# A change to a kernel

A Trainium2 kernel in Tile. Each change is traced through the code before it is run; then its result is given, and at the end why.

## The inputs

From the reference program:

~~~python
D_MODEL = 1024
BATCH = 1
SEQ = 512
DEPTH = 2
GRID_W = 64
CTX_LEN = 256
HEAD_DIM = 64
NA_HEADS = 8
NA_WIN_H = 8
NA_WIN_W = 16
GQA_Q_HEADS = 8
GQA_KV_HEADS = 2
GQA_REP = GQA_Q_HEADS // GQA_KV_HEADS
NA_WIDTH = NA_HEADS * HEAD_DIM
GQA_Q_WIDTH = GQA_Q_HEADS * HEAD_DIM
GQA_KV_WIDTH = GQA_KV_HEADS * HEAD_DIM
IN_SIZES = (NA_WIDTH, NA_WIDTH, NA_WIDTH, GQA_Q_WIDTH, GQA_KV_WIDTH, GQA_KV_WIDTH, D_MODEL, D_MODEL)
IN_COLS = sum(IN_SIZES)
IN_SPLITS = tuple(int(v) for v in np.cumsum(IN_SIZES)[:-1])
D_FF = -(-(8 * D_MODEL) // (3 * 256)) * 256
Q_BLOCK = 128
ROPE_THETA = 10000.0
EPS = 1e-6
SCALE = HEAD_DIM ** -0.5
kernel_name = "hybrid_natten_gqa_prefix_dit"
_drawn_inputs = setup_inputs
def setup_inputs(seed: int = 0) -> dict:
    key = jax.random.key(seed)
    ks = jax.random.split(key, 18)
    f32 = jnp.float32
    nrm = lambda k, shp, sc: jax.random.normal(k, shp, f32) * sc
    return {
        "x": nrm(ks[0], (BATCH, SEQ, D_MODEL), 1.0),
        "c": nrm(ks[1], (BATCH, D_MODEL), 1.0),
        "ctx": nrm(ks[2], (BATCH, CTX_LEN, D_MODEL), 1.0),
        "c_ctx": nrm(ks[3], (D_MODEL,), 1.0),
        "w_mod": nrm(ks[4], (DEPTH, D_MODEL, 6 * D_MODEL), D_MODEL ** -0.5),
        "b_mod": nrm(ks[5], (DEPTH, 6 * D_MODEL), 0.01),
        "norm1": 1.0 + nrm(ks[6], (DEPTH, D_MODEL), 0.02),
        "w_in": nrm(ks[7], (DEPTH, D_MODEL, IN_COLS), D_MODEL ** -0.5),
        "na_rpb": nrm(ks[8], (DEPTH, NA_HEADS, 2 * NA_WIN_H - 1, 2 * NA_WIN_W - 1), 0.1),
        "q_gain": 1.0 + nrm(ks[9], (DEPTH, HEAD_DIM), 0.02),
        "k_gain": 1.0 + nrm(ks[10], (DEPTH, HEAD_DIM), 0.02),
        "w_pa": nrm(ks[11], (DEPTH, NA_WIDTH, D_MODEL), NA_WIDTH ** -0.5),
        "w_pb": nrm(ks[12], (DEPTH, GQA_Q_WIDTH, D_MODEL), GQA_Q_WIDTH ** -0.5),
        "w_o": nrm(ks[13], (DEPTH, D_MODEL, D_MODEL), D_MODEL ** -0.5),
        "norm2": 1.0 + nrm(ks[14], (DEPTH, D_MODEL), 0.02),
        "w_ffn_in": nrm(ks[15], (DEPTH, D_MODEL, 2 * D_FF), D_MODEL ** -0.5),
        "w_ffn_out": nrm(ks[16], (DEPTH, D_FF, D_MODEL), D_FF ** -0.5),
        "final_norm": 1.0 + nrm(ks[17], (D_MODEL,), 0.02),
    }
def setup_inputs(seed=0):
    import zlib
    import numpy as np
    out = dict(_drawn_inputs(seed))
    spreads = {}
    factors = {'b_mod': 2.969,
     'norm1': 8.0,
     'na_rpb': 8.0,
     'q_gain': 8.0,
     'k_gain': 8.0,
     'norm2': 2.89,
     'final_norm': 2.86}
    for name, (base, spread) in spreads.items():
        noise = np.random.default_rng([zlib.crc32(name.encode()), seed]).standard_normal(out[name].shape)
        drawn = base * np.exp(spread * noise) if base else spread * noise
        out[name] = __import__('jax').numpy.asarray(drawn.astype(out[name].dtype))
    for name, factor in factors.items():
        out[name] = (out[name] * factor).astype(out[name].dtype)
    return out
~~~

## The kernel

This version passes the check below. Parts that the changes do not touch are left out, as marked.

~~~python
from collections import deque
from contextlib import ExitStack
import numpy as np
import concourse.bass as bass
import concourse.bacc as bacc
import concourse.tile as tile
from concourse import mybir
from concourse.bass_utils import run_bass_kernel_spmd
F32 = mybir.dt.float32
F32R = mybir.dt.float32r
AF = mybir.ActivationFunctionType
ALU = mybir.AluOpType
AX = mybir.AxisListType
PSUM = bass.MemoryType.PSUM
DRAM = bass.MemoryType.DRAM
P = 128
D = 1024
KB = D // P
S = 512
CTX = 256
T = S + CTX
DEPTH = 2
HD = 64
GRID_W, GRID_H = 64, 8
WIN_W = 16
FF = 2816
FB = FF // P
CHUNK = 4
# ... lines 29 to 31 left out
BIG = 3.0e38
COLS = dict(nq=(0, 4), nk=(512, 4), gq=(1536, 4), gk=(2048, 1), gv=(2176, 1), ga=(2304, 8), gb=(3328, 8))
ORDER = ("gk", "gv", "gq", "nk", "nq", "ga", "gb")
BLOCK = {}
for _n in ORDER:
    for _j in range(COLS[_n][1]):
        BLOCK[_n, _j] = len(BLOCK)
NV0 = len(BLOCK)
# ... lines 40 to 46 stand in the diff
MODS = ((1, 1), (2, 2))
NORM = ((3.0, 3.9), (2.1, 3.6))
PLAN = [
    dict(fill=("nk0 nv0 nq0 gq1 gb0 gq2 gb1 gq3 gb2 gb3 nq1",
               "gb4 nk1 gb5 nq2 nk2 nv1 nq3 nk3 gb6 gb7"),
         early=0.9, reserve=8, hop=0.14, move=3.5, soon=0.5, keep=2,
         busy=12, ctx=0.0, vat=(1, 1), load=2, qt=2, rx=2, slow=(1.1, 1.2, 1)),
    dict(fill=("gq1 gb0 nq0 nv0 gq2 gb1 gq3 gb2 nq1 nk0 gb3",
               "nk1 nk2 nq2 nv1 nk3 gb4 nq3 gb5 gb6 gb7"),
         early=0.8, reserve=2, hop=0.2, move=3, soon=0, keep=2,
         busy=0, ctx=0, vat=(1, 1), load=2.5, qt=2, rx=1, slow=(1, 1, 1)),
# ... lines 58 to 61 left out
SAME = dict(v=0.22, a=0.0, g=0.0, p=0.0)
WARM = 0.8
PROD = 2.5
RATE = dict(a=(0.06, 0.00083, "a"), e=(0.28, 0.00083, "a"), v=(0.065, 0.00105, "v"), w=(0.065, 0.00058, "v"),
            g=(0.07, 0.00218, "g"), p=(0.0, 0.19, "g"))
def drain(steps):
    while True:
        try:
            next(steps)
        except StopIteration as e:
            return e.value
class Until:
    def __init__(self, t, all=False):
        self.t, self.all = t, all
class Filler:
    def __init__(self, steps, cost, slots, keep=0, lead=None):
        self.steps, self.cost, self.slots, self.keep = steps, cost, slots, keep
        self.lead = lead
        self.state = 0 if lead is None else 2
        self.wake = 0.0
class Line:
    def __init__(self):
        self.spans = []
    def take(self, t, cost):
# ... lines 86 to 95 left out
class Flow:
    def __init__(self, fillers, live, pace, hop, slow):
        self.clock = 0.0
        self.slow = slow
        self.hop = hop
        self.held = 0.0
        self.fillers = fillers
        self.live = live
        self.pace = pace
        self.spent = 0.0
        self.cur = None
        self.lines = {e: Line() for e in "avg"}
        self.rings = dict(g=[0.0] * 2, t=[0.0] * 3)
        self.free = 0.0
# ... lines 110 to 173 left out
    def rest(self, t):
        times = [f.wake for f in self.fillers if f.state == 2] + [self.held]
        self.clock = min([v for v in times if v > self.clock] + [t])
# ... lines 177 to 199 left out
class Ops:
    def __init__(self):
        self.ops = []
# ... lines 203 to 237 left out
class Item:
    def __init__(self, scores, width, turns, values, cost, done=None):
        self.scores, self.width, self.turns, self.values = scores, width, turns, values
        self.cost, self.done = cost, done
        self.start = self.at = self.turned = 0.0
# ... lines 243 to 247 left out
class Trunk:
    def __init__(self, tc, nc, dram):
        self.tc, self.nc, self.d = tc, nc, dram
        self.uid = 0
        self.turn = False
        self.ahead = {}
    def name(self, s):
        self.uid += 1
        return f"{s}{self.uid}"
    def slot(self, n, dt=F32, cols=T):
        return self.spool.tile([P, cols], dt, tag="s", name=self.name(n))
    def ps(self, tag, n="ps", cols=512):
        if tag not in self.pbufs:
            tag = "a" if tag == "g" else "t" if "t" in self.pbufs else "n"
        return self.psum[tag].tile([P, cols], F32, tag=tag, bufs=self.pbufs[tag], name=self.name(n))
    def raw(self, src, cols=D, pool=None):
        t = (pool or self.wpool).tile([P, cols], F32, tag="wr", name=self.name("wr"))
        if len(src.shape) == 3:
            self.nc.sync.dma_start(t[:].rearrange("p (j c) -> p j c", j=src.shape[0]), src.rearrange("j p c -> p j c"))
        else:
            self.nc.sync.dma_start(t, src)
        return t
    def weight(self, src, cols, eng=None):
        nc = self.nc
        raw = self.raw(src, cols)
        hi = self.wpool.tile([P, cols], F32R, tag="wh", name=self.name("wh"))
        nc.scalar.activation(hi, raw, AF.Copy)
        lo = self.wpool.tile([P, cols], F32R, tag="wl", name=self.name("wl"))
        (eng or nc.gpsimd).tensor_tensor(lo, raw, hi[:].bitcast(F32), op=ALU.subtract)
        if self.flow:
            self.go(("a", cols), ("v" if eng else "g", cols), at=self.flow.clock + self.plan["load"])
        return hi, lo
    def steps(self, ps, w, rhs, a, b, nk=KB, first=0):
        nc = self.nc
        whi, wlo = w
        rhi, rlo = rhs
        for k in range(nk):
            c = slice((first + k) * P, (first + k + 1) * P)
            for i, (u, v) in enumerate(((whi, rhi), (whi, rlo), (wlo, rhi))):
                nc.tensor.matmul(
                    ps[:, : b - a], u[:, c], v[k][:, a:b],
                    start=(k == 0 and i == 0), stop=(k == nk - 1 and i == 2),
                )
            yield 3 * (b - a) * COL
    def gemm(self, *args):
        drain(self.steps(*args))
    def halves(self, src, n, tag="s"):
        nc = self.nc
        hi, lo = self.slot("hi", F32R), self.slot("lo", F32R)
        nc.scalar.activation(hi[:, :n], src, AF.Copy)
        nc.gpsimd.tensor_tensor(lo[:, :n], src, hi[:, :n].bitcast(F32), op=ALU.subtract)
        return hi, lo
    def constants(self, pool):
        nc, d = self.nc, self.d
        def load(n, shape):
            t = pool.tile(shape, F32, name=n + "_sb")
            nc.sync.dma_start(t, d[n])
            return t
        self.ccol = load("ccol", [P, KB * 2])
        self.ident = load("ident", [P, P])
        self.silu(self.ccol, pool.tile([P, KB * 2], F32, name="silu_t"))
        self.bmod = load("bmod", [P, DEPTH, 48])
        self.norms = load("norms", [P, 2 * DEPTH + 1, KB])
        self.gain = load("gain", [P, 2 * DEPTH])
        self.cos, self.sin = [pool.tile([P, S], F32, name=n) for n in ("cos_sb", "sin_sb")]
        self.ones = pool.tile([P, 1], F32, name="ones")
        nc.vector.memset(self.ones, 1.0 / D)
        self.hones = pool.tile([P, 2], F32, name="hones")
        nc.vector.memset(self.hones, 0.0)
        nc.vector.memset(self.hones[0:HD, 0:1], 1.0 / HD)
        nc.vector.memset(self.hones[HD:P, 1:2], 1.0 / HD)
        self.expo = pool.tile([P, 16], F32, name="expo")
        nc.vector.memset(self.expo, -0.5)
        self.qgain = pool.tile([P, DEPTH], F32, name="qgain")
        nc.vector.tensor_scalar(self.qgain, self.gain[:, 0:DEPTH], QSCALE, None, op0=ALU.mult)
# ... lines 323 to 331 stand in the diff
    def silu(self, c, t):
        nc = self.nc
        nc.scalar.activation(t, c, AF.Tanh, scale=0.5)
        nc.vector.scalar_tensor_tensor(t, t, 1.0, c, op0=ALU.add, op1=ALU.mult)
        nc.vector.tensor_scalar(c, t, 0.5, None, op0=ALU.mult)
    def mod_one(self, l, n, crow):
        nc, d = self.nc, self.d
        w = self.raw(d["wmodT"][l * 48 + n])
        if l == 0 or n < 16:
            junk = self.wpool.tile([P, D], F32, tag="wh", name=self.name("junk"))
            nc.vector.tensor_tensor_reduce(
                junk, w, crow[:, 1], 1.0, 0.0, ALU.mult, ALU.add, self.mod[l][:, 1, n : n + 1])
        nc.vector.tensor_tensor_reduce(
            w, w, crow[:, 0], 1.0, 0.0, ALU.mult, ALU.add, self.mod[l][:, 0, n : n + 1])
    def mod_bias(self, l, lo, up):
        for s in range(2 if l == 0 or up <= 16 else 1):
            m = self.mod[l][:, s, lo:up]
            self.nc.vector.tensor_tensor(m, m, self.bmod[:, l, lo:up], op=ALU.add)
    def derive(self, l, i):
        nc = self.nc
        for s in range(2 if l == 0 or i == 0 else 1):
            o = 24 * i
            nc.vector.scalar_tensor_tensor(
                self.A[l][i][:, s], self.mod[l][:, s, o + 8 : o + 16], 1.0, self.norms[:, 2 * l + i],
                op0=ALU.add, op1=ALU.mult)
    def gates(self, l, i):
        for s in range(2 if l == 0 else 1):
            o = 24 * i + 16
            self.nc.vector.tensor_scalar(
                self.G[l][i][:, s], self.mod[l][:, s, o : o + 8], 0.5, None, op0=ALU.mult)
    def square(self, x, a, b, pool, acc):
        nc = self.nc
        n = b - a
        if acc is None:
# ... lines 366 to 372 left out
    def rstd(self, acc, n, pool, wait=False):
# ... lines 374 to 376 left out
        parts = acc if isinstance(acc, list) else [acc]
# ... lines 378 to 418 left out
    def start(self, h, pool, others):
# ... lines 420 to 424 left out
        crow, junk = row("crow", 2), row("junk", 3)
# ... lines 426 to 428 left out
        tiles, x, sqs, rb, raws = {}, [], [], {}, {}
        todo = Ops()
        add = todo.add
# ... lines 432 to 438 left out
        def unspread(i):
            half = i % 2
# ... lines 441 to 497 left out
        def modulate(k, s, eng):
            a, b = spans[s]
            scale, shift, u = self.A[0][0][:, s, k : k + 1], mod[:, s, k : k + 1], x[k][:, a:b]
# ... lines 501 to 507 left out
        def low(k, eng):
# ... lines 509 to 512 left out
        weights = [[], [], []]
        def wraw(i):
            weights[i].append(self.raw(d["win"][0, BLOCK[names[i]]]))
        def whigh(i):
            weights[i].append(self.wpool.tile([P, D], F32R, tag="wh", name=self.name("wh")))
            nc.scalar.activation(weights[i][1], weights[i][0], AF.Copy)
        def wlow(i, eng):
            weights[i].append(self.wpool.tile([P, D], F32R, tag="wl", name=self.name("wl")))
# ... lines 521 to 532 left out
        loaded, got, free, wdone, sums = [], {}, [], [], []
        products = 0
        last = None
        for what in FIRST.split():
            if what == "x":
# ... lines 538 to 540 left out
                last = add("v", 0.87, total, (k,), [last, sq], 1) if k else sq
                if k < KB - 1:
                    continue
                last = add("v", 0.08, eps, (), [add("p", 1.28, means, (), [last], 0)], 0)
                early = [
# ... lines 546 to 555 left out
            else:
                n, how = int(what[:-1]), what[-1]
                src = d["wmod0"][products] if how == "p" else d["wmodT"][n]
# ... lines 559 to 600 left out
        if "banks" not in tiles:
            tiles["banks"] = [self.ps("n", "mp") for _ in range(2)]
        return tiles["banks"][i % 2]
# ... lines 604 to 618 left out
    def load(self, l, what, j):
        if l == 0 and (what, j) in (("gk", 0), ("gv", 0), ("gq", 0)):
            return None
        return self.weight(self.d["win"][l, BLOCK[what, j]], D)
# ... lines 623 to 689 left out
    def gqa_v(self, l, h, spans, pool, out):
# ... lines 691 to 697 left out
        yield from self.project(w, h, spans, evac, early=1)
        for _ in range(2):
            out.append(self.slot("v", F32R))
        for a, b in spans:
# ... lines 702 to 705 left out
            src = tp[:, : b - a].rearrange("p (t v c) -> p v t c", v=2, c=HD)
# ... lines 707 to 883 left out
    def ctx_item(self, head, score, val, out, r, nr, v, pool, done):
        nc = self.nc
        ps_, pts = [], []
        def soft(s, at):
# ... lines 888 to 894 left out
            for b in range(2):
                c = slice(b * 256, (b + 1) * 256)
                scale = -1.0 if nr is None else nr[:, 8 + 2 * b + v : 9 + 2 * b + v]
# ... lines 898 to 939 left out
    def na_pair(self, head, q, k, val, bias, out, i, pool, done=None):
        nc = self.nc
        zs, pt = [], []
        def scores(s, b):
            if b < 3:
                parts = [(0, 256, P * b)]
            else:
                parts = [(0, P, P * b), (P, 256, 0)]
# ... lines 948 to 953 left out
        def soft(s, b, at):
# ... lines 955 to 964 left out
            free = self.go(("v", S), at=at)
# ... lines 966 to 1037 left out
    def mixing(self, l, h, last, at, todo):
# ... lines 1039 to 1044 left out
        whole = 3 * D * T // P * COL
        vals, qs, ya, yb, gates = {}, {}, {}, {}, []
# ... lines 1047 to 1049 left out
        with (
            tc.tile_pool(name=f"psG{l}", bufs=1, space=PSUM, reuse_waits="tile") as psg,
            tc.tile_pool(name=f"psS{l}", bufs=1, space=PSUM, reuse_waits="tile") as pss,
            tc.tile_pool(name=f"psT{l}", bufs=1, space=PSUM, reuse_waits="tile") as pst,
            tc.tile_pool(name=f"att{l}", bufs=1, reuse_waits="tile") as pool_,
        ):
# ... lines 1056 to 1067 left out
            first, second = [[named[w[:2]][int(w[2])] for w in part.split()] for part in plan["fill"]]
# ... lines 1069 to 1083 left out
                def tile():
                    if j not in tiles:
                        tiles[j] = self.slot("y")
                    return tiles[j]
# ... lines 1088 to 1151 left out
    def merge(self, l, h, ya, yd, gates, spans, pool, beside):
# ... lines 1153 to 1165 left out
        for br, (gname, y) in enumerate((("gb", yb), ("ga", ya))):
# ... lines 1167 to 1171 left out
            for j in range(KB):
                if br == 0 and j < len(gates):
                    t = gates[j]
                elif br == 1 and j < len(ahead):
# ... lines 1176 to 1179 left out
                w = self.weight(d["wp"][l, 1 - br, j], 512)
                for _ in range(MODS[br][j % 2]):
                    if beside:
                        beside.pop(0)()
                if br == 0:
                    mb.append(self.slot("mb"))
                else:
                    hi, lo = self.slot("mh", F32R), self.slot("ml", F32R)
                    merged[0].append(hi)
                    merged[1].append(lo)
                for a, b in spans:
                    pp = self.ps("a", "pp")[:, : b - a]
                    self.gemm(pp, w, yh, a, b, 4)
                    if br == 0:
                        nc.vector.scalar_tensor_tensor(mb[j][:, a:b], t[:, a:b], 1.0, pp, op0=ALU.add, op1=ALU.mult)
                    else:
                        nc.vector.scalar_tensor_tensor(t[:, a:b], t[:, a:b], 1.0, pp, op0=ALU.add, op1=ALU.mult)
                        nc.vector.tensor_tensor(t[:, a:b], t[:, a:b], mb[j][:, a:b], op=ALU.add)
                        nc.scalar.activation(hi[:, a:b], t[:, a:b], AF.Copy)
                        nc.vector.tensor_tensor(lo[:, a:b], t[:, a:b], hi[:, a:b].bitcast(F32), op=ALU.subtract)
        return merged
    def residual(self, l, i, ps, x, j, a, b):
        for f, u, s in kinds(a, b):
            self.nc.vector.scalar_tensor_tensor(
                x[j][:, f:u], ps[:, f - a : u - a], self.G[l][i][:, s, j : j + 1], x[j][:, f:u],
                op0=ALU.mult, op1=ALU.add)
    def out_proj_plain(self, l, merged, x, groups, pool, beside):
        h2 = ([], [])
# ... lines 1208 to 1232 stand in the diff
        right = {}
        for half in range(2):
# ... lines 1235 to 1241 stand in the diff
                self.gemm(ps, w, merged, a, b)
                self.residual(l, 0, ps, x, j, a, b)
                acc = self.square(x[j], a, b, pool, acc)
            if half == 0:
                self.mod_bias(l, 24, 40)
                self.derive(l, 1)
                rb = self.rstd(acc, nh, pool)
                for k in range(KB):
                    self.modulate_half(l, k, x, rb, 0, nh, hf)
                    right.setdefault(("B11", "B21")[k >= KB // 2], []).append(
                        self.cut(hf[k][:, :nh], nh, self.slot, self.nc.vector))
        return right, lambda pool: self.late(l, x, acc, nh, hf, right, pool)
    def late(self, l, x, acc, nh, hf, right, pool):
        nc = self.nc
        half = KB // 2
        yield NORM[l][0]
# ... lines 1258 to 1276 stand in the diff
        for a, b, s in kinds(o, o + nh):
            h = hf[k][:, a:b]
            nc.vector.scalar_tensor_tensor(
                h, x[k][:, a:b], self.A[l][1][:, s, k : k + 1], rb[:, a - o : b - o], op0=ALU.mult, op1=ALU.mult)
            nc.scalar.activation(h, h, AF.Identity, bias=self.mod[l][:, s, 24 + k : 25 + k])
    def cut(self, src, n, slot, low):
        t = slot("r", F32R)
        self.nc.scalar.activation(t[:, :n], src, AF.Copy)
        low.tensor_tensor(t[:, n : 2 * n], src, t[:, :n].bitcast(F32), op=ALU.subtract)
        return t[:, :n], t[:, n : 2 * n]
    def sums(self, one, two, nh, which):
        sub = lambda o, a, b: self.nc.vector.tensor_tensor(o, a, b, op=ALU.subtract)
        b11, b12, b21, b22 = one[:, :nh], one[:, nh : 2 * nh], two[:, :nh], two[:, nh : 2 * nh]
        for w in which.split():
            if w == "T1":
                sub(b11, b12, b11)
            elif w == "T3":
                sub(b12, b22, b12)
            elif w == "T2":
# ... lines 1296 to 1302 stand in the diff
            first = bank not in banks
            if first:
                banks[bank] = self.ps("a", "q" + bank)[:, :nh]
            whi, wlo = left.get(w)
            for k in range(kn):
                hi, lo = right[r][k]
                c = slice(k * P, (k + 1) * P)
                for i, (u, v) in enumerate(((whi, hi), (whi, lo), (wlo, hi))):
                    nc.tensor.matmul(
                        banks[bank], u[:, c], v, start=(first and k == 0 and i == 0), stop=(k == kn - 1 and i == 2),
                        skip_group_check=True)
            return 3 * kn * (nh * COL + FIX)
        def copy(bank):
            t = self.temp(nh)
            nc.scalar.activation(t, banks[bank], AF.Copy)
            return t
        yield mul("u", "A11", "B11")
# ... lines 1320 to 1358 stand in the diff
        self.fpool = pool
        raws, second = {}, {}
        late = late(pool)
        spans = groups
        def slot(f, n):
# ... lines 1364 to 1373 stand in the diff
            nc.scalar.activation(hi, src, AF.Copy)
            nc.vector.tensor_tensor(lo, src, hi[:].bitcast(F32), op=ALU.subtract)
            ph[0].append(hi)
# ... lines 1377 to 1409 stand in the diff
            acc = None
            for j in range(0, KB, 4):
                w = self.weight(d["wfo"][l, j : j + 4, :, c0 * P :], 4 * c * P)
                for i in range(4):
                    ps = self.ps("a", "po")[:, : b - a]
                    drain(self.steps(ps, w, second[chunk], a, b, c, i * c))
                    self.residual(l, 1, ps, x, j + i, a, b)
                    acc = self.square(x[j + i], a, b, pool, acc)
            done(acc, a, b)
    def ffn_plain(self, l, h2, late, x, spans, groups, done, pool, beside):
        nc, d = self.nc, self.d
        for c0, c in CHUNKS:
            ph = ([], [])
            weights, ts = {}, {}
            def part(f, up, a, b):
# ... lines 1425 to 1433 stand in the diff
                    else:
                        ts[f] = pool.tile([P, T], F32, tag="qt", name=self.name("t"))
                t = ts[f]
                ps = self.ps("a", "pf")[:, : b - a]
                yield from self.steps(ps, weights[f, up], h2, a, b)
                if not up:
                    nc.scalar.activation(t[:, a:b], ps, AF.Tanh, scale=0.5)
                    nc.vector.scalar_tensor_tensor(t[:, a:b], t[:, a:b], 1.0, ps, op0=ALU.add, op1=ALU.mult)
                else:
                    hi, lo = ph[0][f - c0], ph[1][f - c0]
                    nc.vector.tensor_tensor(t[:, a:b], t[:, a:b], ps, op=ALU.mult)
                    nc.scalar.activation(hi[:, a:b], t[:, a:b], AF.Copy)
                    nc.vector.tensor_tensor(lo[:, a:b], t[:, a:b], hi[:, a:b].bitcast(F32), op=ALU.subtract)
            first = c0
            if c0 == 0:
                first = 2
                clock, due = 0.0, next(late)
                with self.tc.manual_schedule(engines={mybir.EngineType.PE}):
                    for f, up, g in (
                        (0, 0, 0), (0, 1, 0), (1, 0, 0), (0, 0, 1), (0, 1, 1), (1, 0, 1), (1, 1, 0), (1, 1, 1)):
                        for cost in part(f, up, *groups[g]):
                            clock += cost
                            if due is not None and clock > due:
                                due = next(late, None)
            for f in range(first, c0 + c):
                for up in range(2):
                    for a, b in spans:
                        drain(part(f, up, a, b))
            end = c0 + c == FB
            if end:
                for a, b in groups:
                    acc = None
                    for j in range(0, KB, 2):
                        w = self.weight(d["wfo"][l, j : j + 2, :, c0 * P : (c0 + c) * P], 2 * c * P)
                        for i in range(2):
                            ps = self.ps("a", "po")[:, : b - a]
                            drain(self.steps(ps, w, ph, a, b, c, i * c))
# ... lines 1471 to 1485 left out
    def run(self):
# ... lines 1487 to 1489 left out
        with (
            tc.tile_pool(name="const", bufs=1) as cpool,
            tc.tile_pool(name="small", bufs=1) as small,
            tc.tile_pool(name="w", bufs=1) as wpool,
            tc.tile_pool(name="s", bufs=SLOTS) as self.spool,
            tc.tile_pool(name="dram", bufs=1, space=DRAM) as self.dpool,
        ):
            self.small = _Bufs(small, dict(hr=6))
            self.wpool = _Bufs(wpool, dict(wr=4, wh=3, wl=3))
            self.pbufs = dict(a=3, n=5)
            h = ([], [])
            with (
                tc.tile_pool(name="ps0n", bufs=1, space=PSUM, reuse_waits="tile") as psn,
                tc.tile_pool(name="ps0", bufs=1, space=PSUM, reuse_waits="tile") as psa,
                tc.tile_pool(name="n0", bufs=1, reuse_waits="tile") as pool_,
            ):
                self.psum = dict(n=psn, a=psa)
                pool = _Bufs(pool_, dict(rs=1, row=5, more=1, wr=5), dict(qt=self.spool))
                self.constants(cpool)
                at = Front()
                spare = _Bufs(None, {}, dict(qt=self.spool))
                todo = self.prologue(0, h, joint, spare, at)
                self.start(h, pool, todo)
            xd = [self.dpool.tile([P, S], F32, name=f"xd{k}") for k in range(KB)]
            for l in range(DEPTH):
                last = l == DEPTH - 1
                spans = joint[:1] if last else joint
                groups = [(0, 256), (256, 512)] if last else joint
                n = spans[-1][1]
                nh = n // 2
                ya, yd, gates = self.mixing(l, h, last, at, todo)
                self.pbufs = dict(a=6, n=2)
                with (
                    tc.tile_pool(name=f"psMn{l}", bufs=1, space=PSUM, reuse_waits="tile") as psn,
                    tc.tile_pool(name=f"psM{l}", bufs=1, space=PSUM, reuse_waits="tile") as psa,
                    ExitStack() as stack,
# ... lines 1526 to 1553 stand in the diff
                        pool = _Bufs(pool_, dict(own, rs=2), None if last else slots)
                        def following(acc, a, b):
                            if a < S:
                                for k in range(KB):
                                    nc.sync.dma_start(xd[k][:, a:b], x[k][:, a:b])
                            self.modulated(l + 1, 0, x, acc, a, b, h, pool)
                        def final(acc, a, b):
                            n = b - a
                            rb = self.rstd(acc, n, pool)
                            for k, up in ((0, 2), (2, 5), (5, 8)):
                                o = self.slot("o")[:, : (up - k) * n].rearrange("p (k c) -> p k c", c=n)
                                for i in range(up - k):
                                    nc.scalar.activation(
                                        o[:, i], x[k + i][:, a:b], AF.Copy,
                                        scale=self.norms[:, 2 * DEPTH, k + i : k + i + 1])
                                nc.vector.tensor_tensor(
                                    o, o, rb[:, :n].unsqueeze(1).to_broadcast([P, up - k, n]), op=ALU.mult)
                                nc.sync.dma_start(d["out"][k:up, :, a:b].rearrange("k p c -> p k c"), o)
                        if last:
                            self.ffn_plain(l, right, late(pool), x, spans, groups, final, pool, beside)
                        else:
                            self.ffn(l, right, late, x, spans, groups, nh, following, pool, beside)
                    if not last:
                        at = Front()
                        todo = self.prologue(l + 1, h, joint[:1], spare, at)
                        for g in todo:
                            next(g)
                        for g in todo:
                            reach(g)
# ... lines 1583 to 1615 stand in the diff
        self.u = self.ready = None
    def silu(self, part, ps, more):
        nc = self.t.nc
        s = self.t.temp(self.nh)
        nc.vector.tensor_tensor(s, ps, more, op=ALU.add)
        nc.scalar.activation(part, s, AF.Tanh, scale=0.5)
        nc.vector.scalar_tensor_tensor(part, part, 1.0, s, op0=ALU.add, op1=ALU.mult)
    def c11(self, ps, p1):
        r = self.raws[self.f] = self.t.slot("ph")
        self.lo, self.up = r[:, : self.nh], r[:, self.nh : 2 * self.nh]
        self.silu(self.lo, ps, p1)
    def c12(self, ps, u2):
        self.silu(self.up, ps, u2)
        self.both()
    def c22(self, ps, u3):
        self.u = self.t.temp(self.nh)
        self.t.nc.vector.tensor_tensor(self.u, ps, u3, op=ALU.add)
        self.both()
    def both(self):
        if self.ready:
            self.t.nc.vector.tensor_tensor(self.up, self.up, self.u, op=ALU.mult)
        self.ready = True
    def c21(self, ps):
        self.t.nc.vector.tensor_tensor(self.lo, self.lo, ps, op=ALU.mult)
    def done(self):
        self.ended(self.f)
def reach(g):
    while not isinstance(next(g), Until):
        pass
class Front:
    def __init__(self):
        self.kk, self.vv, self.gqs, self.keys = [], [], {}, {}
class _Bufs:
    def __init__(self, pool, bufs, other=None):
        self.pool, self.bufs, self.other = pool, bufs, other or {}
    def tile(self, shape, dt, tag=None, bufs=None, name=None):
        if tag in self.other:
            return self.other[tag].tile([P, T], dt, tag="s", name=name)
        return self.pool.tile(shape, dt, tag=tag, bufs=bufs or self.bufs[tag], name=name)
# ... lines 1655 to 1657 left out
def _constants():
    f = np.float32
    tok = _positions()
    half = HD // 2
# ... lines 1662 to 1672 left out
    return dict(cos=cos, sin=sin, ident=np.eye(P, dtype=f)), np.stack(inside, axis=1)
def _layout(a):
# ... lines 1675 to 1682 left out
    for l in range(DEPTH):
        parts = [blocks(w[l][:, COLS[n][0] : COLS[n][0] + P * COLS[n][1]]) for n in ORDER]
# ... lines 1685 to 1693 left out
    d = dict(
        x=x.T.reshape(KB, P, T),
        ccol=np.stack([a["c"][0], a["c_ctx"]]).reshape(2, KB, P).transpose(2, 1, 0).reshape(P, KB * 2),
        crow=np.stack([a["c"][0], a["c_ctx"]]),
# ... lines 1698 to 1705 left out
        wo=np.stack([blocks(a["w_o"][l]) for l in range(DEPTH)]),
        wfi=np.stack([blocks(fi[l]) for l in range(DEPTH)]),
        wfo=np.stack([blocks(a["w_ffn_out"][l]) for l in range(DEPTH)]),
# ... lines 1709 to 1713 left out
def kernel(**inputs):
    arrays = _layout({k: np.asarray(v) for k, v in inputs.items()})
    nc = bacc.Bacc("TRN2", target_bir_lowering=False, num_devices=1, dynamic_dma_scratch_size=32)
    dram = {k: nc.dram_tensor(k, v.shape, mybir.dt.from_np(v.dtype), kind="ExternalInput").ap() for k, v in arrays.items()}
    dram["out"] = nc.dram_tensor("out", (KB, P, S), F32, kind="ExternalOutput").ap()
# ... lines 1719 to 1725 left out
~~~

## The check

Each version is built for the chip and then run in the instruction-level simulator with its race detector on. The run must end, and the outputs must be finite and agree with the reference within bounds. A version can fail by a data race, a semaphore race, a deadlock, NaN or inf, wrong values, a read of memory that it has not written, or a refusal by the build. The simulator fills memory that was never written with NaN and refuses most reads of bytes that still belong to an earlier tile. Tile gives a tile its slot at its first write; tiles of one tag take their slots in the order in which the code first writes them, while other ready work may be reordered; a deadlock over slots is found when the kernel is built. The race detector takes semaphore waits and drains, with what follows from them, as order. Queue order serves between TensorE's matmuls and transposes, except in the row-tile case below; on another engine it does not order a compute instruction's write after an earlier compute instruction's read, whatever the distance. It also counts as data races, when nothing orders them, two engines on one PSUM bank and 32-partition quadrant, reads included; two matmuls from different row tiles of one tiling mode into one bank and quadrant; and two Pool instructions in which different Q7 cores both read or both write the same 16 partitions, the cores being counted from each operand's start partition. A wait on an engine's compute instruction covers its earlier compute instructions. Most reads of SBUF or PSUM bytes last written under another tensor's name are refused, padding included.

## Change 1, to the kernel above

~~~diff
--- before.py
+++ after.py
@@ -40,7 +40,8 @@
 COL = 0.216 / 512
 PASS = 0.109
 FIX = 0.0133
-EARLY, TEMPS = 3, 7
+EARLY, TEMPS = 2, 7
+FREE = 0.27, 0.42
 SLOTS = 45
 ATT_P, ATT_PT = 4, 8
 GA = 1
@@ -323,9 +324,9 @@
         self.mod = [pool.tile([P, 2, 48], F32, name=f"mod{l}") for l in range(DEPTH)]
         self.A = [[pool.tile([P, 2, KB], F32, name=f"A{l}_{i}") for i in range(2)] for l in range(DEPTH)]
         self.G = [[pool.tile([P, 2, KB], F32, name=f"G{l}_{i}") for i in range(2)] for l in range(DEPTH)]
-    def conditions(self, pool, count):
-        crow = pool.tile([P, count, D], F32, name=self.name("crow"))
-        for s in range(count):
+    def conditions(self, pool):
+        crow = pool.tile([P, 2, D], F32, name=self.name("crow"))
+        for s in range(2):
             self.nc.sync.dma_start(crow[:, s], self.d["crow"][s : s + 1].to_broadcast([P, D]))
             self.silu(crow[:, s], self.wpool.tile([P, D], F32, tag="wh", name=self.name("junk")))
         return crow
@@ -1208,25 +1209,22 @@
         for a, b in groups:
             acc = None
             for j in range(KB):
-                w = self.weight(self.d["wo"][l, j], D)
+                w = self.weight(self.d["wo"][l, j], D, self.nc.vector)
                 if beside:
                     beside.pop(0)()
                 ps = self.ps("a", "po")[:, : b - a]
                 self.gemm(ps, w, merged, a, b)
                 self.residual(l, 0, ps, x, j, a, b)
                 acc = self.square(x[j], a, b, pool, acc)
-            if a == 0:
-                self.mod_bias(l, 24, 40)
-                self.derive(l, 1)
             if b == groups[-1][1]:
                 return h2, lambda pool: self.norm(l, 1, x, acc, a, b, h2, pool)
             self.modulated(l, 1, x, acc, a, b, h2, pool)
-    def split(self, src, n, low=None):
+    def split(self, src, n):
         nc = self.nc
         self.turn = not self.turn
         t = self.wpool.tile([P, D], F32R, tag=("wh", "wl")[self.turn], name=self.name("w2"))
         nc.scalar.activation(t[:, :n], src, AF.Copy)
-        (low or nc.gpsimd).tensor_tensor(t[:, n : 2 * n], src, t[:, :n].bitcast(F32), op=ALU.subtract)
+        nc.vector.tensor_tensor(t[:, n : 2 * n], src, t[:, :n].bitcast(F32), op=ALU.subtract)
         return t[:, :n], t[:, n : 2 * n]
     def out_proj(self, l, merged, x, nh, pool, beside):
         hf = [self.slot("hf") for _ in range(KB)]
@@ -1235,7 +1233,7 @@
             a, b = half * nh, half * nh + nh
             acc = None
             for j in range(KB):
-                w = self.weight(self.d["wo"][l, j], D)
+                w = self.weight(self.d["wo"][l, j], D, self.nc.vector)
                 if beside:
                     beside.pop(0)()
                 ps = self.ps("a", "po")[:, :nh]
@@ -1258,19 +1256,24 @@
         st = self.rstd(acc, nh, pool, True)
         yield NORM[l][1]
         rb = self.spread(st, nh // P, pool)
-        for k in (*range(half, KB), *range(half)):
+        spare = lambda n, dt: pool.tile([P, T], dt, tag="ps", name=self.name(n))
+        for k in range(KB):
             self.modulate_half(l, k, x, rb, 1, nh, hf)
-            if k >= half:
-                right.setdefault("B22", []).append(self.cut(hf[k][:, nh : 2 * nh], nh, self.slot, nc.vector))
+            right.setdefault(("B12", "B22")[k >= half], []).append(
+                self.cut(hf[k][:, nh : 2 * nh], nh, spare if k < half else self.slot, nc.vector))
+        yield 0.0
         for k in range(half):
             self.sums(hf[k], hf[k + half], nh, "T1 T3 T2")
             right.setdefault("T2", []).append(self.cut(hf[k + half][:, nh : 2 * nh], nh, self.slot, nc.vector))
+            yield 0.0
         for k in range(half):
             right.setdefault("T1", []).append(self.cut(hf[k][:, :nh], nh, self.slot, nc.vector))
+            yield 0.0
         for k in range(half):
-            right.setdefault("T3", []).append(self.cut(hf[k][:, nh : 2 * nh], nh, self.slot, nc.gpsimd))
+            right.setdefault("T3", []).append(self.cut(hf[k][:, nh : 2 * nh], nh, self.slot, nc.vector))
             self.sums(hf[k], hf[k + half], nh, "T4")
             right.setdefault("T4", []).append(self.cut(hf[k + half][:, :nh], nh, self.slot, nc.vector))
+            yield 0.0
     def modulate_half(self, l, k, x, rb, half, nh, hf):
         nc = self.nc
         o = half * nh
@@ -1296,7 +1299,7 @@
                 sub(b22, b22, b11)
             else:
                 sub(b21, b21, b22)
-    def quad(self, left, right, kn, nh, take, early=False):
+    def quad(self, left, right, kn, nh, take):
         nc = self.nc
         banks = {}
         def mul(bank, w, r):
@@ -1320,39 +1323,33 @@
         p1 = copy("u")
         yield mul("c", "A12", "B21")
         take.c11(banks["c"], p1)
-        if early:
-            yield None
-            yield mul("v", "S4", "B22")
-            p3 = copy("v")
         yield mul("u", "S2", "T2")
         u2 = copy("u")
         yield mul("v", "S1", "T1")
-        if early:
-            take.c12(banks["v"], u2)
         yield mul("u", "S3", "T3")
         u3 = copy("u")
-        if early:
-            nc.vector.tensor_tensor(u3, u3, p3, op=ALU.subtract)
         take.c22(banks["v"], u3)
         yield None
         yield mul("u", "A22", "T4")
         take.c21(banks["u"])
-        if not early:
-            yield mul("v", "S4", "B22")
-            take.c12(banks["v"], u2)
+        yield mul("v", "S4", "B22")
+        take.c12(banks["v"], u2)
         take.done()
     def temp(self, nh):
         return self.fpool.tile([P, nh], F32, tag="tt", name=self.name("tt"))
+    def marked(self, steps, mark):
+        for v in steps:
+            yield v, mark
     def weave(self, quads):
         tail = ()
-        for q in quads:
+        for mark, q in quads:
             for n, v in enumerate(q):
                 if v is None:
                     break
-                yield v
+                yield v, mark
                 if n == 0:
                     yield from tail
-            tail = q
+            tail = self.marked(q, mark)
         yield from tail
     def ffn(self, l, right, late, x, spans, groups, nh, done, pool, beside):
         nc, d = self.nc, self.d
@@ -1364,10 +1361,26 @@
             return pool.tile([P, T], F32R, tag="ps", name=self.name(n)) if f % 2 else self.slot(n, F32R)
         def raw(f, up):
             return self.raw(d["wfi"][l, 2 * f + up], D)
-        def hidden(f, early=False):
-            load = lambda whole: [raw(f, up) for up in range(1 + (whole or not early))]
-            left = Quarters(self, load, D // 2, "A11 S1 A22")
-            return self.quad(left, right, KB // 2, nh, Hidden(self, f, nh, raws, ended), early)
+        def hidden(f):
+            left = Quarters(self, lambda: [raw(f, up) for up in range(2)], D // 2)
+            return self.quad(left, right, KB // 2, nh, Hidden(self, f, nh, raws, ended))
+        weights = {}
+        def whole(f, up, half):
+            if (f, up) not in weights:
+                weights[f, up] = self.weight(d["wfi"][l, 2 * f + up], D, nc.vector)
+                if not up:
+                    raws[f] = self.slot("ph")
+            t = raws[f][:, half * nh : (half + 1) * nh]
+            rhs = right[("B11", "B12")[half]] + right[("B21", "B22")[half]]
+            ps = self.ps("a", "pf")[:, :nh]
+            yield from self.steps(ps, weights[f, up], list(zip(*rhs)), 0, nh)
+            if not up:
+                nc.scalar.activation(t, ps, AF.Tanh, scale=0.5)
+                nc.vector.scalar_tensor_tensor(t, t, 1.0, ps, op0=ALU.add, op1=ALU.mult)
+            else:
+                nc.vector.tensor_tensor(t, t, ps, op=ALU.mult)
+                if half:
+                    ended(f)
         def ended(f):
             ph, src = second.setdefault(f // CHUNK, ([], [])), raws[f][:, : 2 * nh]
             hi, lo = slot(f, "ph"), slot(f, "pl")
@@ -1377,33 +1390,38 @@
             ph[1].append(lo)
         def outputs(chunk):
             for j in range(KB):
-                w = self.weight(d["wfo"][l, j, :, chunk * CHUNK * P : (chunk + 1) * CHUNK * P], CHUNK * P)
+                w = self.weight(
+                    d["wfo"][l, j, :, chunk * CHUNK * P : (chunk + 1) * CHUNK * P], CHUNK * P, nc.vector)
                 for a, b in spans:
                     ps = self.ps("a", "po")[:, : b - a]
                     yield from self.steps(ps, w, second[chunk], a, b, CHUNK)
                     self.residual(l, 1, ps, x, j, a, b)
         def rest():
-            for f in range(FB):
-                yield early[f] if f < EARLY else hidden(f)
+            for f in range(EARLY, FB):
+                yield FREE[0], hidden(f)
                 if f % CHUNK == 0 and f >= CHUNK:
-                    yield outputs(f // CHUNK - 1)
-        early = [hidden(f, True) for f in range(EARLY)]
+                    yield FREE[1], outputs(f // CHUNK - 1)
         clock, due = 0.0, next(late)
         with self.tc.manual_schedule(engines={mybir.EngineType.PE}):
-            for q in early:
-                for cost in q:
-                    if cost is None:
-                        break
+            for f, up, half in (
+                (0, 0, 0), (0, 1, 0), (1, 0, 0), (0, 0, 1), (0, 1, 1), (1, 0, 1), (1, 1, 0), (1, 1, 1)):
+                while half and len(right.get("B22", ())) < KB // 2:
+                    due = next(late)
+                for cost in whole(f, up, half):
                     clock += cost
                     if due is not None and clock > due:
                         due = next(late, None)
-            while due is not None:
-                due = next(late, None)
-            for n, _ in enumerate(self.weave(rest())):
-                if beside and n % 12 == 11:
-                    beside.pop(0)()
+            for _ in late:
+                pass
+            free = 0.0
+            for v, share in self.weave(rest()):
+                free += v * share
+                if beside and free > 0.0:
+                    cost, one = beside.pop(0)
+                    one()
+                    free -= cost
         while beside:
-            beside.pop(0)()
+            beside.pop(0)[1]()
         chunk = (FB - 1) // CHUNK
         c0, c = chunk * CHUNK, FB - chunk * CHUNK
         for a, b in groups:
@@ -1425,9 +1443,6 @@
                 if (f, up) not in weights:
                     weights[f, up] = self.weight(d["wfi"][l, 2 * f + up], D)
                     if up:
-                        for _ in range(0 if f < 4 else 4):
-                            if beside:
-                                beside.pop(0)()
                         hi, lo = self.slot("ph", F32R), self.slot("pl", F32R)
                         ph[0].append(hi)
                         ph[1].append(lo)
@@ -1526,28 +1541,39 @@
                 ):
                     self.psum = dict(n=psn, a=psa)
                     slots = dict(acc=self.spool, sq=self.spool, u=self.spool)
-                    crow = self.conditions(stack.enter_context(
-                        tc.tile_pool(name=f"c{l}", bufs=1, reuse_waits="tile")), 1 if last else 2)
-                    one = lambda l, n: lambda: self.mod_one(l, n, crow)
-                    beside = [one(l, n) for n in range(16, 48)]
+                    beside = []
+                    if not last:
+                        crow = self.conditions(stack.enter_context(
+                            tc.tile_pool(name=f"c{l}", bufs=1, reuse_waits="tile")))
+                        one = lambda l, n: lambda: self.mod_one(l, n, crow)
+                        beside = [one(0, n) for n in range(16, 40)]
                     with tc.tile_pool(name=f"m{l}", bufs=1, reuse_waits="tile") as pool_:
                         pool = _Bufs(pool_, dict(rs=2, qt=5), slots)
                         merged = self.merge(l, h, ya, yd, gates, spans, pool, beside)
-                        self.mod_bias(l, 16, 24)
-                        self.gates(l, 0)
+                        if not last:
+                            self.mod_bias(0, 16, 24)
+                            self.gates(0, 0)
                         x = []
                         for k in range(KB):
                             x.append(self.slot("x"))
                             nc.sync.dma_start(x[k][:, :n], d["x"][k] if l == 0 else xd[k])
                         project = self.out_proj_plain if last else self.out_proj
                         right, late = project(l, merged, x, groups if last else nh, pool, beside)
-                        self.mod_bias(l, 40, 48)
-                        self.gates(l, 1)
                     if not last:
+                        def gate2():
+                            self.mod_bias(0, 40, 48)
+                            self.gates(0, 1)
                         def rest():
                             self.mod_bias(1, 0, 16)
+                            self.mod_bias(1, 16, 48)
                             self.derive(1, 0)
-                        beside = [one(1, n) for n in range(16)] + [rest]
+                            self.derive(1, 1)
+                            self.gates(1, 0)
+                            self.gates(1, 1)
+                        first = [one(0, n) for n in range(40, 48)]
+                        first[-1] = lambda last=first[-1]: (last(), gate2())
+                        beside = [(2.6, f) for f in first]
+                        beside += [(2.6 if n < 16 else 1.3, one(1, n)) for n in range(48)] + [(1.5, rest)]
                     h = ([], [])
                     with tc.tile_pool(name=f"f{l}", bufs=1, reuse_waits="tile") as pool_:
                         own = dict(acc=2, sq=2, u=2, qt=5) if last else dict(ws=1, tt=TEMPS, ps=7)
@@ -1583,33 +1609,24 @@
 def kinds(a, b):
     return [(f, u, s) for f, u, s in ((a, min(b, S), 0), (max(a, S), b, 1)) if f < u]
 class Quarters:
-    def __init__(self, trunk, load, n, lows):
-        self.t, self.load, self.n = trunk, load, n
-        self.lows = {key: trunk.nc.gpsimd for key in lows.split()}
-        self.parts, self.s1 = [], None
-    def parted(self, whole):
-        n = self.n
-        self.parts = [w[:, i * n : (i + 1) * n] for w in self.load(whole) for i in range(w.shape[1] // n)]
+    def __init__(self, trunk, load, n):
+        self.t, self.n = trunk, n
+        self.parts = [w[:, i * n : (i + 1) * n] for w in load() for i in range(w.shape[1] // n)]
+        self.s1 = None
     def get(self, key):
         if key not in ("A11", "A12") and self.s1 is None:
-            if len(self.parts) < 4:
-                self.parted(True)
             v = self.t.nc.vector
             a11, a12, a21, a22 = self.parts
             self.s1 = self.t.fpool.tile([P, D // 2], F32, tag="ws", name=self.t.name("ws"))[:, : self.n]
             v.tensor_tensor(self.s1, a21, a22, op=ALU.add)
             v.tensor_tensor(a21, a11, a21, op=ALU.subtract)
             v.tensor_tensor(a11, self.s1, a11, op=ALU.subtract)
-        elif not self.parts:
-            self.parted(False)
         if key == "S4":
             a11, a12 = self.parts[:2]
             self.t.nc.vector.tensor_tensor(a12, a12, a11, op=ALU.subtract)
-        low = self.lows.get(key, self.t.nc.vector)
         if key == "S1":
-            return self.t.split(self.s1, self.n, low)
-        part = self.parts[("A11", "A12", "S3", "A22").index(dict(S2="A11", S4="A12").get(key, key))]
-        return self.t.split(part, self.n, low)
+            return self.t.split(self.s1, self.n)
+        return self.t.split(self.parts[("A11", "A12", "S3", "A22").index(dict(S2="A11", S4="A12").get(key, key))], self.n)
 class Hidden:
     def __init__(self, trunk, f, nh, raws, ended):
         self.t, self.f, self.nh, self.raws, self.ended = trunk, f, nh, raws, ended
~~~

### Trace

1. The hunks in order.
- Constants: `EARLY` goes from 3 to 2, and `FREE = 0.27, 0.42` is new.
- `conditions`: always two crow rows.
- `out_proj_plain`, `out_proj`: the low half of each weight moves to VectorE. The plain form loses `mod_bias(l, 24, 40)` and `derive(l, 1)`.
- `split`: its low half always runs on VectorE.
- `late`: B12 cuts go into pool tag "ps" (7 bufs), and there are more yields.
- `quad`: the early branch is gone, leaving seven products into banks u, c, v.
- `weave`/`marked`: pairs of cost and share.
- `ffn`: f = 0, 1 become plain products through `whole`. `rest` starts at f = 2, and `beside` is popped by a budget.
- `ffn_plain`: pops removed.
- `run`: modulation columns 0:40..47 and 1:0..47 move into layer 0's ffn, together with `gate2`.
- `Quarters`: loads eagerly.

2. Layer 0 columns 16 to 39. `beside = [one(0, n) for n in range(16, 40)]` has 24 entries. `merge` pops `MODS[br][j % 2]` per j, which is 8 × 1 + 8 × 2 = 24, so all of them run there. `mod_bias(0, 16, 24)` and `gates(0, 0)` follow. `out_proj` finds the list empty at `if beside:`, and at half 0 runs `mod_bias(l, 24, 40)` and `derive(l, 1)`. Every input is written before those reads.

3. Layer 1's modulation. All 48 columns and `rest` sit in the ffn list, and `while beside:` empties whatever remains. For n ≥ 16, `mod_one` writes row 0 only. `mod_bias(1, 16, 48)` has up = 48, so it loops over s = 0 only. `derive(1, 1)` and `gates(1, i)` also take s = 0 only. `derive(1, 0)` takes both rows of columns 8..15, which `if l == 0 or n < 16` covers. The removals in `out_proj_plain` and `ffn_plain` are thus made good.

4. `whole`. Its rhs for half 0 is B11 + B21, eight (hi, lo) pairs of nh columns, and for half 1 it is B12 + B22. `steps` slices 0:nh of each. The list has four half-0 and four half-1 entries, and `raws[f]` is created by up = 0 before up = 1 reads it. (0,1,1) ends f = 0 and (1,1,1) ends f = 1, after both halves. Could half 1 find B12 missing? `while half and len(right.get("B22", ())) < KB // 2: due = next(late)` holds it, and B12 is filled for k < 4, before B22 in the same loop. The second half is covered.

5. Weight slots. (0,0), (0,1), (1,0) fill three "wh" and three "wl". (1,1) is first loaded at the seventh entry, after (0,0,1), the last use of the first pair. No cycle follows from these lines. For tag "ps": four B12 tiles, then two for f = 1, make 6 of 7. f = 3 needs two more, and B12's last reader is `whole`, earlier in PE order. That too closes.

6. The "s" tag in `late`: x 8, hf 8, B11/B21 8 and B22 4 give 28. T2 and T1 bring 36. T3/T4 add two per k while a pair of hf ends, so the peak is near 38. `raws` and the ph/pl of f = 0 keep it below 45. At f = 4: 8 + 12 + 16 + 4 + 2 + raws at 1 or 2 is 43 or 44. It fits as far as the printed lines show.

7. `gate2`. Where is `self.G[0][1]` written? `constants` only creates the tile. The old `self.gates(l, 1)` after `project` is removed. The only printed writer for layer 0 is `gate2`, in `first[-1]`, the eighth entry of `beside`. The reader is `self.residual(l, 1, ps, x, j, a, b)` in `outputs`, through `self.G[l][i][:, s, j : j + 1]`. Does the eighth pop precede the first such residual?

8. The costs. T = 768, so nh = 384. COL = 0.216/512 = 0.000421875, and nh·COL = 0.162. A product yields 3·4·(0.162 + 0.0133) = 2.1036, and times 0.27 that is 0.568. The last layer has `joint[:1]` with groups up to 512, so joint[0] is taken as (0, 512). An `outputs` step then yields 3·512·COL = 0.648, times 0.42 = 0.272. With 384 columns it would be less.

9. `weave` by hand.
- hidden(2): five yields, then None.
- hidden(3): one, the tail's two, then four = 7.
- hidden(4): also 7. That makes 19.
- Then f = 4 satisfies `f % CHUNK == 0 and f >= CHUNK`, so outputs(0) follows: one yield, hidden(4)'s two tail products, three more yields, then the residual for j = 0.

The budget so far is 21 × 0.568 + 4 × 0.272 = 11.93 + 1.09 = 13.02.

10. Pops. `free > 0.0` pops and subtracts 2.6, so pop m happens once the running sum exceeds 2.6·(m − 1). Thresholds 0, 2.6, 5.2, 7.8, 10.4 and 13.0 are passed: six pops at most, covering columns 40..45. The eighth needs more than 18.2. No pop happens in the `whole` phase, whose loop never touches `beside`, nor in `for _ in late`. The residual for j = 0 is therefore traced with `G[0][1]` unwritten.

11. Could the scheduler rescue it? Dependencies follow traced order. A read traced before the write makes the later write wait for the read, not the reverse. The residual therefore reads bytes of `G0_1` that nothing has written. From 13.02 to 18.2 takes another 5.2/0.272 ≈ 19 output steps, so several j and both spans are affected. Could lines left out write G? `start` holds layer 0's early columns, but columns 40..47 first exist through `one(0, n)` in this list, so a correct gate cannot come earlier.

12. Remaining places. `Quarters` now loads both raws at construction: two "wr" per quad of four bufs, and `hidden(f)` is only built when `rest` advances. `v.tensor_tensor` on SBUF is legal. In `quad`, bank v takes S1 and then S4 after `c22` read its intermediate value; the accumulation continues with start False, and the Trainium skill's PSUM page allows a synchronised read in the middle of a group.

13. Weighing. The unwritten gate is certain on every schedule, since it depends only on trace-time arithmetic. The slot counts look tight but show no cycle. The forecast is a read of never-written memory at the first layer-0 ffn output residual. NaN would be its consequence if the read itself were let through.

Verdict before the run: it reads memory that it has not written, or goes out of bounds (chance of passing: 4 in 100).

### Result

The version read memory that it had not written, or went out of bounds.

~~~text
RuntimeError: Attempt to read data for sbuf tensor G0_1_111 (id: 25) accessed memory that's uninitialized
~~~

## Trying a fix

Steps 7 to 11 found this fault. `G0_1_111` is the tile `G0_1`, read by `self.residual(l, 1, ...)` in `outputs` before `gate2` writes it. The repair tried here brings the eighth pop before 13.02 of budget; the costs of `first` do so without moving later pops.

~~~diff
--- before.py
+++ after.py
@@ -1573,5 +1573,5 @@
                         first = [one(0, n) for n in range(40, 48)]
                         first[-1] = lambda last=first[-1]: (last(), gate2())
-                        beside = [(2.6, f) for f in first]
+                        beside = [(1.3, f) for f in first[:-1]] + [(11.7, first[-1])]
                         beside += [(2.6 if n < 16 else 1.3, one(1, n)) for n in range(48)] + [(1.5, rest)]
                     h = ([], [])
~~~

The eighth pop now needs 7 × 1.3 = 9.1, which the seventeenth product passes at 9.66, before `outputs(0)` starts. The eight costs still total 20.8, so the layer 1 pops stay put. The new risk is a cycle over "wr" and "wh"; the pops follow products 1, 3, 5, 7, 10, 12, 14 and 17, never the sixth or thirteenth, where two quads hold all four raws. A further hidden fault after the gate remains possible, but a pass is likelier. Chance of passing: 82 in 100.

The patched version passed the check.

The run confirms that the gate is now written before its first reader, and that the denser early pops build without a deadlock; no chip ran the patched version. The patch cures the fault by program order and drops no part of the change. It gives up the even spread of layer 0's last eight columns: no pop falls between 9.66 and 20.8. The order still rests on a cost sum, and 0.568 per product rests on the left-out `joint`.

## Why change 1 failed

Tile orders conflicting accesses as the code traces them, so here the read traced before the write does not wait for it. The rule that decides the case, that a VectorE instruction may not read SBUF bytes never written, comes from the check.

Before the change, `self.mod_bias(l, 40, 48)` and `self.gates(l, 1)` stood after `project(...)`, at a fixed place ahead of the ffn, and all 32 columns had been popped in `merge` and `out_proj` by then.

A chip would scale the ffn output blocks traced before `gate2` by whatever those SBUF bytes held, so the values would be wrong there too (not run).

The trace in hindsight. Steps 7 to 10 decided it, and their recount holds: 2.1036 and 0.648 per step, 19 + 2 products and a sum of 13.02. One side remark is wrong and another is likely wrong, and neither decides the result. Step 1 says that layer 1's columns 0..47 move into layer 0's ffn, but columns 0..15 were already popped there before the change. Step 11's 19 output steps charge every step at 512 columns; the second span of `joint` likely has 256, at 0.136 a step, so about 27 steps lie between 13.02 and 18.2, and several j and both spans are still affected.

Step 8 took `joint[0]` as (0, 512), a definition not printed; with 384 columns the sum is about 12.74 and the result is the same. Step 11's remark about `start` rests on left-out lines, and the message settles that nothing there wrote the gate. The doubts about slots in steps 5 and 6 are settled by the patched version, which built and passed, for its own order of pops.

To carry over. When a write that stood at a fixed place is moved into a list popped by a cost budget, sum the budget up to the first traced reader and compare it with the threshold of the entry that writes.
